# A change to a kernel

A Trainium2 kernel in raw Bass. Each change is traced through the code before it is run; then its result is given, and at the end why.

## The inputs

From the reference program:

~~~python
D_MODEL = 1024
BATCH = 1
SEQ = 256
DEPTH = 2
N_MIXERS = 2
EPS = 1e-6
GLA_HEADS = 4
GLA_DK = D_MODEL // 2 // GLA_HEADS
GLA_DV = D_MODEL // GLA_HEADS
GLA_GATE_RANK = 16
GLA_GATE_NORM = 16.0
GLA_CHUNK = 64
GLA_IN = 2 * GLA_HEADS * GLA_DK + 2 * GLA_HEADS * GLA_DV + GLA_GATE_RANK
MOBA_HEADS = 8
MOBA_HD = D_MODEL // MOBA_HEADS
MOBA_BLOCK = 256
MOBA_TOPK = 3
MOBA_QCHUNK = 64
MOBA_IN = 3 * MOBA_HEADS * MOBA_HD
ROPE_THETA = 10000.0
D_FF = 4 * D_MODEL
N_GLA_LAYERS = (DEPTH + 1) // 2
N_MOBA_LAYERS = DEPTH // 2
kernel_name = "hybrid_gla_moba_adaln_trunk"
_drawn_inputs = setup_inputs
def setup_inputs(seed: int = 0) -> dict:
    key = jax.random.key(seed)
    ks = jax.random.split(key, 20)
    D = D_MODEL
    nrm = lambda k, shape, fan_in: jax.random.normal(k, shape, jnp.float32) * (fan_in ** -0.5)
    x = jax.random.normal(ks[0], (BATCH, SEQ, D), jnp.float32)
    c = jax.random.normal(ks[1], (BATCH, D), jnp.float32)
    positions = jnp.broadcast_to(jnp.arange(SEQ, dtype=jnp.int32), (BATCH, SEQ))
    return {
        "x": x,
        "c": c,
        "positions": positions,
        "ada_w": nrm(ks[2], (DEPTH, D, 6 * D), D),
        "ada_b": 0.01 * jax.random.normal(ks[3], (DEPTH, 6 * D), jnp.float32),
        "norm_mix_g": 1.0 + 0.05 * jax.random.normal(ks[4], (DEPTH, D), jnp.float32),
        "norm_mlp_g": 1.0 + 0.05 * jax.random.normal(ks[5], (DEPTH, D), jnp.float32),
        "gla_w_in": nrm(ks[6], (N_GLA_LAYERS, D, GLA_IN), D),
        "gla_w_gate_up": nrm(ks[7], (N_GLA_LAYERS, GLA_GATE_RANK, GLA_HEADS * GLA_DK), GLA_GATE_RANK),
        "gla_b_gate": 0.01 * jax.random.normal(ks[8], (N_GLA_LAYERS, GLA_HEADS * GLA_DK), jnp.float32),
        "gla_onorm_g": 1.0 + 0.05 * jax.random.normal(ks[9], (N_GLA_LAYERS, GLA_DV), jnp.float32),
        "gla_w_out": nrm(ks[10], (N_GLA_LAYERS, GLA_HEADS * GLA_DV, D), GLA_HEADS * GLA_DV),
        "moba_w_in": nrm(ks[11], (N_MOBA_LAYERS, D, MOBA_IN), D),
        "moba_q_norm_g": 1.0 + 0.05 * jax.random.normal(ks[12], (N_MOBA_LAYERS, MOBA_HD), jnp.float32),
        "moba_k_norm_g": 1.0 + 0.05 * jax.random.normal(ks[13], (N_MOBA_LAYERS, MOBA_HD), jnp.float32),
        "moba_w_out": nrm(ks[14], (N_MOBA_LAYERS, MOBA_HEADS * MOBA_HD, D), MOBA_HEADS * MOBA_HD),
        "mlp_w1": nrm(ks[15], (DEPTH, D, D_FF), D),
        "mlp_w2": nrm(ks[16], (DEPTH, D_FF, D), D_FF),
    }
def setup_inputs(seed=0):
    import zlib
    import numpy as np
    out = dict(_drawn_inputs(seed))
    spreads = {}
    factors = {'gla_b_gate': 8.0, 'moba_q_norm_g': 8.0, 'moba_k_norm_g': 8.0}
    for name, (base, spread) in spreads.items():
        noise = np.random.default_rng([zlib.crc32(name.encode()), seed]).standard_normal(out[name].shape)
        drawn = base * np.exp(spread * noise) if base else spread * noise
        out[name] = __import__('jax').numpy.asarray(drawn.astype(out[name].dtype))
    for name, factor in factors.items():
        out[name] = (out[name] * factor).astype(out[name].dtype)
    return out
~~~

## The kernel

This version passes the check below. Parts that the changes do not touch are left out, as marked.

~~~python
from contextlib import ExitStack
import concourse.bass as bass
from concourse import mybir
F32 = mybir.dt.float32
F32R = mybir.dt.float32r
I32 = mybir.dt.int32
ALU = mybir.AluOpType
ACT = mybir.ActivationFunctionType
X_AXIS = mybir.AxisListType.X
P = 128
TB = 2
COLS = 512
RAW = 4
SPLIT = 4
UNIT = 1024
ADA_ACC = 8
L = 64
EPS = 1e-6
NEG = -1.0e30
MAGIC = 1.5 * 2.0 ** 23
TWO_PI = (6.28125, 0.0019350051879882812, 3.019916050561733e-07)
def trunk_kernel(nc, x_d, c_d, pos_d, ada_w, ada_b, mix_g, mlp_g, gla_in, gla_up, gla_bg, gla_og,
                 gla_out, moba_in, moba_qg, moba_kg, moba_out, w1_d, w2_d, eye_d, keep_d, amask_d,
                 restart_d, invf_d, out_d):
    DEPTH, D = mix_g.shape
    KC = D // P
    SEQ = x_d.shape[1]
    RANK, HDK = gla_up.shape[1:]
    DV = gla_og.shape[1]
    GH = gla_out.shape[1] // DV
    DK = HDK // GH
    NCH = SEQ // L
    HD = moba_qg.shape[1]
# ... lines 34 to 36 left out
    assert (SEQ, D, DK, HD, DV) == (TB * P, 1024, P, P, 256) and D == 2 * COLS and 2 * GH == MH
    MIX_BLOCKS = 8
# ... lines 39 to 48 stand in the diff
        def sb(name, shape, dt=F32):
            return ctx.enter_context(nc.sbuf_tensor(name, shape, dt))
        def sem(name):
            return ctx.enter_context(nc.semaphore(name))
# ... lines 53 to 55 left out
        ada_raw = sb("ada_raw", [P, 2, KC // 2, COLS])
        ada_acc = sb("ada_acc", [P, ADA_ACC, COLS])
        x = sb("x", [P, TB, D])
        a_hi = sb("a_hi", [P, KC, SEQ], F32R)
        a_lo = sb("a_lo", [P, KC, SEQ], F32R)
# ... lines 61 to 63 left out
        eye = sb("eye", [P, P])
# ... lines 65 to 67 left out
        cols = sb("cols", [P, P])
        sel = sb("sel", [P, 1])
        c_act = sb("c_act", [P, KC])
        modc = sb("modc", [P, DEPTH, 4, KC])
        stat = sb("stat", [P, 192])
# ... lines 73 to 80 left out
        trig = sb("trig", [P, 2, TB * HD // 2])
        K1 = 1024
# ... lines 83 to 88 left out
        def area(at, *shape):
            n = 1
            for s in shape:
                n *= s
            assert at + n <= ARENA
            v = arena[:, at:at + n]
            if len(shape) == 2:
                v = v.rearrange("p (a b) -> p a b", a=shape[0])
            elif len(shape) == 3:
                v = v.rearrange("p (a b c) -> p a b c", a=shape[0], b=shape[1])
            return v
        xn = area(0, TB, D)
# ... lines 101 to 120 left out
        restart = area(12 * K1, GH * NCH, L)
# ... lines 122 to 132 left out
        gains = area(12 * K1 + 512, 2, HD)
        turns = area(14 * K1, 2, TB * HD // 2)
        ang = area(14 * K1 + 256, TB * HD // 2)
# ... lines 136 to 142 stand in the diff
        late_acc = area(8 * K1, 4, COLS)
        ada_row = area(13 * K1, 2, COLS)[0:97]
        ps = ctx.enter_context(nc.psum_tensor("ps", [P, 8, COLS], F32))
        S_SS, S_LN, S_R0, S_V, S_B, S_RS = 0, 8, 16, 24, 32, 40
        S_O = 48
        S_B2 = (S_O, 160)
# ... lines 149 to 155 stand in the diff
                                                 sem("pos_cp"))
        tab_in, con_in, mask_in = sem("tab_in"), sem("con_in"), sem("mask_in")
        restart_ok = sem("restart_ok")
        gb_in = [sem(f"gb_in{i}") for i in range(DEPTH)]
        hi_made, lo_made = sem("hi_made"), sem("lo_made")
        unit_used = sem("unit_used")
# ... lines 162 to 168 stand in the diff
        c_in, c_T, c_ok = sem("c_in"), sem("c_T"), sem("c_ok")
        vec_T, vec_ok = sem("vec_T"), sem("vec_ok")
        mod_T, mod_red, mod_ok = sem("mod_T"), sem("mod_red"), sem("mod_ok")
# ... lines 172 to 176 left out
        ss_ok, ln_ok, r0_ok, xn_ok = sem("ss_ok"), sem("ln_ok"), sem("r0_ok"), sem("xn_ok")
        xT_ok, hA_ok, hD_ok = sem("xT_ok"), sem("hA_ok"), sem("hD_ok")
        ahi_ok, a_ok = sem("ahi_ok"), sem("a_ok")
# ... lines 180 to 197 left out
        C_MIX, C_MLP = 0, DEPTH * KC
        C_BG = C_MLP + DEPTH * KC
# ... lines 200 to 206 stand in the diff
        SCORES_AT = [(4, 1), (4, 2), (4, 3), (5, 0), (5, 1), (5, 2), (5, 3), (6, 0)]
        PROBS_AT = [(4, 3), (5, 0), (5, 1), (5, 2), (5, 3), (6, 0), (6, 1), (6, 2)]
# ... lines 209 to 212 left out
        def tile(tb):
            return slice(tb * P, (tb + 1) * P)
# ... lines 215 to 218 left out
        def pair_of(b):
            two = late_acc[:, b - 18:b - 16] if 18 <= b < 22 else ada_acc[:, acc_slot(b):acc_slot(b) + 2]
            return two.rearrange("p a n -> p (a n)")
        def in_bank(n, tb):
            return 4 + 2 * (n % 2) + tb
# ... lines 224 to 240 left out
        def ss_done(i, half):
            return i + 1 if i < TB else TB + 2 * (i - TB) + half + 1
# ... lines 243 to 255 stand in the diff
            def vec(at, n, src):
                nc.gpsimd.dma_start(rows[at:at + n, :], src).then_inc(vec_in, 16)
            nc.gpsimd.dma_start(pos_i[:, :], pos_d[0, :].rearrange("(b p) -> b p", p=P)).then_inc(pos_in, 16)
            vec(C_MIX, DEPTH * KC, mix_g.rearrange("l (k p) -> (l k) p", p=P))
            vec(C_MLP, DEPTH * KC, mlp_g.rearrange("l (k p) -> (l k) p", p=P))
            vec(C_BG, GH, gla_bg[0, :].rearrange("(k p) -> k p", p=P))
            for l in range(DEPTH):
                for s in range(2):
                    vec(C_AB + (2 * l + s) * 2 * KC, 2 * KC,
                        ada_b[l, 3 * s * D:(3 * s + 2) * D].rearrange("(k p) -> k p", p=P))
            nc.gpsimd.memset(glr_w[:, :, :], 0.0).then_inc(pool_set, 1)
# ... lines 267 to 273 stand in the diff
                                    ).then_inc(glr_in, 16)
            for k in range(4):
                nc.gpsimd.dma_start(glr_up[32 * k:32 * k + RANK, :], gla_up[0]).then_inc(glr_in, 16)
            def load(s):
                b, q = 4 + 2 * (s // 4), s % 4
                l, n = b // 12, b % 12
# ... lines 280 to 287 stand in the diff
            for s in range(2, 4 * N_PAIRS_ADA):
                pool.wait_ge(ada_mac, 2 * (s - 1))
                load(s)
                if s == 5:
                    nc.gpsimd.dma_start(amask[:, :], amask_d).then_inc(mask_in, 16)
                    for i in range(2):
                        nc.gpsimd.dma_start(gates[:, i], ada_b[0:1, (3 * i + 2) * D:(3 * i + 3) * D].to_broadcast([P, D])
# ... lines 295 to 307 stand in the diff
                dst = w_raw[:, slot]
                if src.shape[1] == COLS:
                    dst = dst.rearrange("p u (k n) -> p (u k) n", k=2)
                sp.dma_start(dst, src.rearrange("(k p) n -> p k n", p=P)).then_inc(raw_in[slot], 16)
            sp.dma_start(c_rows[:, :], c_d[0, :].rearrange("(k p) -> k p", p=P)).then_inc(c_in, 16)
# ... lines 313 to 321 stand in the diff
                                 ).then_inc(gb_in[l], 16)
            def rotary_in():
                sp.wait_ge(unit_used, mlp_base[0] + 4)
                sp.dma_start(gains[:, 0], moba_qg.to_broadcast([P, HD])).then_inc(tab_in, 16)
                sp.dma_start(gains[:, 1], moba_kg.to_broadcast([P, HD])).then_inc(tab_in, 16)
# ... lines 327 to 335 stand in the diff
                        k = 2 * (n - 6) + d
# ... lines 337 to 346 stand in the diff
            def mlp(l):
                base = mlp_base[l] // 2
                def w1(j, d, m, slot):
                    load_piece(m, slot, w1_d[l, 4 * d * P:4 * (d + 1) * P, bass.ds(j * COLS, COLS)])
# ... lines 351 to 370 left out
            for tb in range(TB):
                for half in range(2):
                    cs = slice(half * COLS, (half + 1) * COLS)
                    sp.wait_ge(x_new, x_done(2 * DEPTH, tb, half))
                    sp.dma_start(out_d[0, tb * P:(tb + 1) * P, cs], x[:, tb, cs]).then_inc(out_sem, 16)
            sp.wait_ge(out_sem, 2 * TB * 16)
        @block.tensor
        def _(pe):
            mm, tr = nc.tensor.matmul, nc.tensor.transpose
            def three(out, hi, lo, slot, wc, first, last):
                mm(out, hi, w_hi[:, slot, wc], start=first, stop=False)
                mm(out, hi, w_lo[:, slot, wc], start=False, stop=False)
                return mm(out, lo, w_hi[:, slot, wc], start=False, stop=last)
# ... lines 384 to 414 left out
            def project(u0, banks, a_wait=None, side={}):
                for u in range(4):
                    pe.wait_ge(lo_made, u0 + u + 1)
                    if a_wait is not None:
                        pe.wait_ge(a_ok, a_wait + u + 1)
# ... lines 420 to 424 left out
                    z.then_inc(unit_used, 1)
                    if u in side:
                        side[u]()
            def project_tiles(u0, banks, a_wait=None, side={}, y_done=False):
                for tb in range(TB):
                    for u in range(4):
                        if tb == 0:
                            pe.wait_ge(lo_made, u0 + u + 1)
                        if a_wait is not None:
                            pe.wait_ge(a_ok, a_wait + 4 * tb + u + 1)
# ... lines 435 to 437 left out
                        if tb == 1:
                            z.then_inc(unit_used, 1)
# ... lines 440 to 450 left out
            def turn_mods(v, bank):
                pe.wait_ge(mod_row_ok, v)
# ... lines 453 to 476 stand in the diff
                pe.wait_ge(ada_mac, 8 * (ada_turn(b) + 1))
                mm(ps[:, bank, :], ones[:, :], ada_acc[:, acc_slot(b)], start=True, stop=True).then_inc(gate_p, 1)
            def turn_norm(v, tb):
                pe.wait_ge(xn_ok, 2 * v + tb + 1)
                if v > 0 and tb == 1:
                    pe.wait_ge(a_ok, A_NORM[v] + 4)
# ... lines 483 to 507 stand in the diff
                for h in (2 * pair, 2 * pair + 1):
                    for k in (2 * h, 2 * h + 1):
                        for tb in range(TB):
                            z = tr(ps[:, 4 + h, (k % 2) * SEQ + tb * P:(k % 2) * SEQ + (tb + 1) * P],
                                   o_tok[:, tb, k * P:(k + 1) * P], eye[:, :])
                    z.then_inc(oT_ok, 1)
            def out_project(side, side2):
                def turn():
                    pe.wait_ge(a_ok, A_OUT[0] + 4)
                    pe.wait_ge(mod_red, 4 + 1)
# ... lines 518 to 602 left out
            def gla():
                def glr():
# ... lines 605 to 609 left out
                def logits():
# ... lines 611 to 655 left out
                def output(pair):
                    pe.wait_ge(st_ok, 3 + pair)
                    for tb in range(TB):
                        for h in (2 * pair, 2 * pair + 1):
                            o = ps[:, 2 * pair + tb, (h % 2) * DV:(h % 2 + 1) * DV]
                            z = mm(o, att[:, tb, h, :], g_v[:, tb, h * DV:(h + 1) * DV], start=True, stop=True)
                            for c in (2 * tb, 2 * tb + 1):
                                if c == 0:
                                    continue
                                q = slice(64 * (c % 2), 64 * (c % 2) + 64)
# ... lines 666 to 702 stand in the diff
                turn_o(0)
# ... lines 704 to 706 left out
            def moba():
                def gate1():
                    pe.wait_ge(a_ok, A_NORM[2] + 8)
# ... lines 710 to 722 left out
                def scores(h):
                    if h == 6:
                        pe.wait_ge(a_ok, A_OUT[1] + 1)
# ... lines 726 to 728 left out
                    bank = 0 if h < 6 else 4
# ... lines 730 to 732 left out
                def turn_p(h):
                    if h == 5:
                        pe.wait_ge(a_ok, A_OUT[1] + 2)
# ... lines 736 to 817 left out
        def _(act):
            A = nc.scalar.activation
            steps = [0]
            def link(ins):
                steps[0] += 1
                ins.then_inc(act_step, 1)
                act.wait_ge(act_step, steps[0])
            def hi(u, c, round_):
# ... lines 826 to 836 left out
                elif isinstance(u, int) and spare_stage(u - 4):
                    act.wait_ge(unit_used, u - 2 * SPLIT + 1)
                elif not (isinstance(u, int) and u < SPLIT):
                    act.wait_ge(unit_used, u - SPLIT + 1)
                dst = unit_hi(u) if v else w_hi[:, c % SPLIT]
                A(dst, w_raw[:, c // 2, c % 2], ACT.Copy).then_inc(hi_made, 1)
            def hi_at(u):
                hi(u, u % 8, u // 8)
            def mod_rows(v, bank):
                act.wait_ge(mod_p, v)
                A(mod_row[:, v % 2], ps[:, bank, :], ACT.Copy).then_inc(mod_row_ok, 1)
            def squares(v, tb):
                i = 2 * v + tb
                at = stat[:, S_SS + i:S_SS + i + 1]
                if v == 0:
                    act.wait_ge(x_in[tb], 16)
                    A(xn[:, tb], x[:, tb], ACT.Square, accum_out=at).then_inc(ss_ok, 1)
                    mean = eps[:, :]
                else:
                    mean = stat[:, S_MS + i:S_MS + i + 1]
                    for half in range(2):
                        cs = slice(half * COLS, (half + 1) * COLS)
                        act.wait_ge(x_new, x_done(v, tb, half))
                        A(xn[:, tb, cs], x[:, tb, cs], ACT.Square, accum_out=at if half else mean).then_inc(ss_ok, 1)
                        if half == 0:
                            act.wait_ge(ss_ok, ss_done(i, 0))
                            A(mean, mean, ACT.Identity, scale=1.0 / D, bias=eps[:, :]).then_inc(ms_ok, 1)
                    act.wait_ge(ms_ok, i - 1)
                act.wait_ge(ss_ok, ss_done(i, 1))
                A(stat[:, S_LN + i:S_LN + i + 1], at, ACT.Ln, scale=1.0 / D, bias=mean).then_inc(ln_ok, 1)
                act.wait_ge(ln_ok, i + 1)
                A(stat[:, S_R0 + i:S_R0 + i + 1], stat[:, S_LN + i:S_LN + i + 1], ACT.Exp, scale=-0.5
                  ).then_inc(r0_ok, 1)
# ... lines 870 to 876 stand in the diff
                    A(hT[:, k, ts], ps[:, bank, at + ts.start:at + ts.stop], ACT.Identity,
                      scale=modc[:, l, 2 * s + 1, k:k + 1], bias=modc[:, l, 2 * s, k:k + 1]).then_inc(hA_ok, 1)
                    act.wait_ge(hA_ok, i0 + q + 1)
# ... lines 880 to 893 stand in the diff
                        bank, at = chunk_at(v, k)
                        z = A(hT[:, k, ts], ps[:, bank, at + ts.start:at + ts.stop], ACT.Identity,
                              scale=modc[:, l, 2 * s + 1, k:k + 1], bias=modc[:, l, 2 * s, k:k + 1])
                    z.then_inc(hA_ok, 1)
                    act.wait_ge(hA_ok, i0 + q + 1)
                    A(a_hi[:, 2 * q:2 * q + 2, ts], hT[:, 2 * q:2 * q + 2, ts], ACT.Copy).then_inc(ahi_ok, 1)
# ... lines 900 to 919 stand in the diff
            def norm(v):
                u0 = (mix_base, mlp_base)[v % 2][v // 2]
# ... lines 922 to 926 left out
                for u in range(6, 8):
                    hi_at(u0 + u)
                modulate_tile(v, 1, range(4))
            def o_hi(l, q):
# ... lines 931 to 937 stand in the diff
                def glr():
                    act.wait_ge(glr_p, 1)
                    A(glrT[:, :], ps[:, 0, 0:SEQ], ACT.Copy).then_inc(glr_ok, 1)
                def softplus():
                    act.wait_ge(z_p, 1)
                    for h in range(GH):
                        if h == 2:
                            act.wait_ge(z_ok, 2)
                        A(g_t[:, h], ps[:, h // 2, (h % 2) * SEQ:(h % 2 + 1) * SEQ], ACT.Abs,
                          bias=cols[:, C_BG + h:C_BG + h + 1]).then_inc(za_ok, 1)
                    act.wait_ge(za_ok, GH)
                    link(A(g_t, g_t, ACT.Exp, scale=-1.0))
                    A(g_t, g_t, ACT.Ln, bias=1.0).then_inc(ez_ok, 1)
                def decays():
                    act.wait_ge(G_ok, 1)
                    A(g_i, g_s, ACT.Exp, scale=-1.0 / 16).then_inc(eG_ok, 1)
                    A(g_t, g_t, ACT.Exp, scale=1.0 / 16).then_inc(eG_ok, 1)
                    A(g_e, g_s, ACT.Exp, scale=1.0 / 16).then_inc(eG_ok, 1)
# ... lines 956 to 960 left out
                def o_squares(pair):
                    act.wait_ge(o_p, pair + 1)
                    for tb in range(TB):
                        for h in (2 * pair, 2 * pair + 1):
                            j = S_O + 4 * tb + h
                            A(o_tok[:, tb, h * DV:(h + 1) * DV],
                              ps[:, 2 * pair + tb, (h % 2) * DV:(h % 2 + 1) * DV],
                              ACT.Square, accum_out=stat[:, j:j + 1]).then_inc(oss_ok, 1)
                def o_root():
                    act.wait_ge(oss_ok, 8)
                    link(A(stat[:, S_O + 8:S_O + 16], stat[:, S_O:S_O + 8], ACT.Ln, scale=1.0 / DV, bias=eps[:, :]))
                    A(stat[:, S_O + 16:S_O + 24], stat[:, S_O + 8:S_O + 16], ACT.Exp, scale=-0.5).then_inc(or0_ok, 1)
# ... lines 973 to 1142 left out
        def _(dve):
            V = nc.vector
            steps, ada_done = [0], [0]
            def link(ins):
                steps[0] += 1
                ins.then_inc(dve_step, 1)
                dve.wait_ge(dve_step, steps[0])
# ... lines 1150 to 1161 left out
            def lo_at(u):
                lo(u, u % 8)
            def ada():
                s = ada_done[0]
                ada_done[0] += 1
                q, acc, raw = s % 4, pair_of(4 + 2 * (s // 4)), ada_pair(s)
                dve.wait_ge(ada_sw_in[s % 2], 16 * (s // 2 + 1))
                for k in range(2):
                    w, c = raw[:, k], c_act[:, 2 * q + k:2 * q + k + 1]
                    if q == 0 and k == 0:
                        z = V.tensor_scalar(acc, w, c, None, ALU.mult)
                    else:
# ... lines 1174 to 1190 stand in the diff
                m = ps[:, bank, :].rearrange("p (q i r) -> p i q r", q=4, i=4)[:, :, :, 0]
                at = C_AB + (4 * l + 2 * s) * KC
                V.tensor_tensor(modc[:, l, 2 * s:2 * s + 2].rearrange("p a (b q) -> p (a b) q", q=4), m,
                                cols[:, at:at + 2 * KC].rearrange("p (i q) -> p i q", q=4), ALU.add
                                ).then_inc(mod_red, 1)
                dve.wait_ge(mod_red, 4 + v)
                g = (C_MLP if s else C_MIX) + l * KC
                m = modc[:, l, 2 * s + 1]
                V.scalar_tensor_tensor(m, m, 1.0, cols[:, g:g + KC], op0=ALU.add, op1=ALU.mult
                                       ).then_inc(mod_ok, 1)
            def gate(i, bank):
# ... lines 1202 to 1204 left out
                V.tensor_tensor(g, ps[:, bank, :], g, ALU.add).then_inc(gate_ok, 1)
# ... lines 1206 to 1210 left out
            def scaled(v, tb):
# ... lines 1212 to 1221 left out
                link(V.scalar_tensor_tensor(b, r0, ms, r0, op0=ALU.mult, op1=ALU.mult))
                link(V.tensor_scalar(b, b, -0.5, 1.5, ALU.mult, ALU.add))
# ... lines 1224 to 1230 stand in the diff
                    dve.wait_ge(xT_ok, i0 + 2 * (q // 2) + 2)
                    V.tensor_scalar(hT[:, k, ts], ps[:, bank, at + ts.start:at + ts.stop],
                                    modc[:, l, 2 * s + 1, k:k + 1], modc[:, l, 2 * s, k:k + 1],
                                    ALU.mult, ALU.add).then_inc(hD_ok, 1)
                for q in quarters:
                    odd(q)
                for q in quarters:
                    if before is not None:
                        before(q)
                    a_low(a0 + q, q, hT[:, 2 * q:2 * q + 2, ts], ts)
            def first_norm():
                for tb in range(TB):
                    scaled(0, tb)
# ... lines 1244 to 1266 stand in the diff
            def norm(v):
                l, s = v // 2, v % 2
                u0 = (mix_base, mlp_base)[s][l]
# ... lines 1270 to 1276 left out
                dve.wait_ge(unit_used, u0)
# ... lines 1278 to 1287 left out
            def a_low(i, q, src, ts):
                dve.wait_ge(ahi_ok, i + 1)
                V.tensor_tensor(a_lo[:, 2 * q:2 * q + 2, ts], src, a_hi[:, 2 * q:2 * q + 2, ts].bitcast(F32),
                                ALU.subtract).then_inc(a_ok, 1)
# ... lines 1292 to 1294 left out
            def residual(mlp_, s, half, tb, between=None):
# ... lines 1296 to 1300 left out
                V.tensor_tensor(x[:, tb, cs], x[:, tb, cs], t, ALU.add).then_inc(x_new, 1)
# ... lines 1302 to 1312 left out
            def gla():
                def logits():
# ... lines 1315 to 1411 left out
            def moba():
# ... lines 1413 to 1423 left out
                def rotate(n):
                    t = tab[:, 1 - n % 2, 1].rearrange("p (a s d) -> p a s d", a=TB, s=2)
                    for tb in range(TB):
                        src = b_tok[n % 2][:, tb].rearrange("p (h s d) -> p h s d", h=4, s=2)
# ... lines 1428 to 1492 left out
            def mlp(l):
# ... lines 1494 to 1539 left out
                if l + 1 == DEPTH:
                    dve.wait_ge(y_ok, 8)
# ... lines 1542 to 1553 stand in the diff
                link(z)
# ... lines 1555 to 1570 stand in the diff
                dve.wait_ge(sc_ok, 1)
                dve.wait_ge(tab_in, 32)
                H2 = HD // 2
# ... lines 1574 to 1584 left out
            V.memset(ones[:, :], 1.0).then_inc(set_up, 1)
            link(V.memset(sel[:, :], 0.0))
# ... lines 1587 to 1593 stand in the diff
                    gla()
# ... lines 1595 to 1610 left out
    after = i[:, None] <= i[None, :]
# ... lines 1612 to 1633 left out
~~~

## The check

Each version is built for the chip and then run in the instruction-level simulator with its race detector on. The run must end, and the outputs must be finite and agree with the reference within bounds. A version can fail by a data race, a semaphore race, a deadlock, NaN or inf, wrong values, a read of memory that it has not written, or a refusal by the build. The simulator fills memory that was never written with NaN and refuses most reads of bytes that still belong to an earlier tile.

## Change 1, to the kernel above

~~~diff
--- before.py
+++ after.py
@@ -39,10 +39,7 @@
     mix_base = [l * 4 * (MIX_BLOCKS + 2 * NJ) for l in range(DEPTH)]
     mlp_base = [b + 4 * MIX_BLOCKS for b in mix_base]
     MIX_IN = [[1, 0, 2, 3, 4, 5], [2, 0, 3, 1, 4, 5]]
-    FIRST = [(0, 0), (0, 1), (1, 0), (1, 1), (0, 2), (0, 3), (1, 2), (1, 3)]
-    FIRST_DONE = [6, 8]
     mix_w = [(gla_in[0], gla_out[0]), (moba_in[0], moba_out[0])]
-    ADA_PE = [0, 2, 1, 3]
     ADA_STEPS = [2, 4, 3, 4, 3, 4, 2]
     ctx = ExitStack()
     with ctx:
@@ -136,7 +133,10 @@
         inv_f = area(14 * K1 + 384, HD // 2)
         pos_f = area(12 * K1, P)[0:TB]
         c_rows = area(2 * K1, P)[0:KC]
-        ada_pre = [area((4 + 2 * i) * K1, KC // 2, COLS) for i in range(4)]
+        def quarter(q):
+            if q in (1, 2):
+                return area(4 * q * K1, 2, KC, 2 * P)
+            return ada_raw.rearrange("p s k (a n) -> p s (k a) n", a=2)
         mod_row = area(2 * K1, 2, COLS)
         spare_hi = {v: spare[:, (0 if v == 2 else 2):(4 if v == 2 else 6)] for v in (1, 2, 3)}
         spare_lo = {v: spare[:, (4 if v == 2 else 6):(8 if v == 2 else 10)] for v in (1, 2, 3)}
@@ -149,7 +149,6 @@
         S_MX = 112
         S_MS = 180
         raw_in = [sem(f"raw_in{i}") for i in range(RAW)]
-        ada_in = [sem(f"ada_in{i}") for i in range(2)]
         vec_in, glr_in, out_sem = sem("vec_in"), sem("glr_in"), sem("out_sem")
         x_in = [sem(f"x_in{i}") for i in range(TB)]
         ang_in, pos_in, pos_ok, pos_T, pos_cp = (sem("ang_in"), sem("pos_in"), sem("pos_ok"), sem("pos_T"),
@@ -162,7 +161,7 @@
         ada_mac = sem("ada_mac")
         set_up, pool_set = sem("set_up"), sem("pool_set")
         ada_sw_in = [sem(f"ada_sw_in{i}") for i in range(2)]
-        ada_pre_in = [sem(f"ada_pre_in{i}") for i in range(4)]
+        quarter_in = [sem(f"quarter_in{q}") for q in range(4)]
         ada_pe = sem("ada_pe")
         row_ok = sem("row_ok")
         col_T = sem("col_T")
@@ -200,7 +199,7 @@
         C_AB = C_BG + GH
         N_ROWS = C_AB + DEPTH * 4 * KC
         N_VEC = 3 + 2 * DEPTH
-        ADA_FIRST = ADA_PE
+        ROW_BANK, COL_BANK = (6, 0, 0, 0), (7, 1, 1, 1)
         SETS_SILU_SIN, SETS_LN_EXP = "silu_and_others", "natural_log_exp_and_others"
         def ada_turn(b):
             return b // 2 - 2
@@ -243,13 +242,14 @@
         def x_done(v, tb, half):
             return 4 * (v - 1) + 2 * tb + half + 1
         def chunk_at(v, k):
+            if v == 0:
+                return (k, 0) if k < 4 else (2 + k % 2, (k - 4) // 2 * SEQ)
             return norm_bank(v) + 2 * (k // 4) + k % 2, ((k % 4) // 2) * SEQ
         block = ctx.enter_context(nc.Block())
         def ada_pair(s):
             return ada_raw[:, s % 2].rearrange("p (k a) n -> p k (a n)", k=2)
-        def ada_part(b, half):
-            l, n = b // 12, b % 12
-            src = ada_w[l, half * 4 * P:(half + 1) * 4 * P, n * COLS:(n + 1) * COLS]
+        def ada_quarter(q, vec):
+            src = ada_w[0, :, vec * D + 2 * q * P:vec * D + 2 * (q + 1) * P]
             return src.rearrange("(k p) n -> p k n", p=P)
         @block.gpsimd
         def _(pool):
@@ -267,7 +267,7 @@
             nc.gpsimd.memset(glr_up[:, :], 0.0).then_inc(pool_set, 1)
             pool.wait_ge(pool_set, 2)
             nc.gpsimd.dma_start(inv_f[:, :], invf_d.to_broadcast([P, HD // 2])).then_inc(ang_in, 16)
-            pool.wait_ge(ada_pe, 6)
+            pool.wait_ge(ada_pe, 3)
             with nc.allow_non_contiguous_dma(reason="sixteen columns"):
                 nc.gpsimd.dma_start(glr_w[:, :, 0:RANK],
                                     gla_in[0, :, gla_in.shape[2] - RANK:].rearrange("(k p) n -> p k n", p=P)
@@ -280,8 +280,8 @@
                 src = ada_w[l, q * 2 * P:(q + 1) * 2 * P, n * COLS:(n + 2) * COLS]
                 nc.gpsimd.dma_start(ada_pair(s), src.rearrange("(k p) n -> p k n", p=P)
                                     ).then_inc(ada_sw_in[s % 2], 16)
+            pool.wait_ge(ada_pe, 4)
             for s in range(2):
-                pool.wait_ge(ada_pe, 6 + s + 1)
                 load(s)
             nc.gpsimd.dma_start(keep[:, :], keep_d).then_inc(con_in, 16)
             nc.gpsimd.dma_start(onorm[:, :], gla_og.to_broadcast([P, DV])).then_inc(con_in, 16)
@@ -295,13 +295,11 @@
                                             ).then_inc(gb_in[0], 16)
         @block.sync
         def _(sp):
-            def load_ada(b, half):
-                if b == 3:
-                    sp.wait_ge(ada_pe, half + 1)
-                sp.dma_start(ada_raw[:, half], ada_part(b, half)).then_inc(ada_in[half], 16)
-            def load_pre(i, b):
-                for half in range(2):
-                    sp.dma_start(ada_pre[2 * i + half], ada_part(b, half)).then_inc(ada_pre_in[2 * i + half], 16)
+            def load_quarter(q):
+                if q == 3:
+                    sp.wait_ge(ada_pe, 1)
+                for vec in range(2):
+                    sp.dma_start(quarter(q)[:, vec], ada_quarter(q, vec)).then_inc(quarter_in[q], 16)
             def load_piece(m, slot, src):
                 if not (isinstance(m, int) and m < RAW):
                     sp.wait_ge(lo_made, 2 * (m - RAW) + 2)
@@ -313,9 +311,6 @@
             sp.dma_start(eye[:, :], eye_d).then_inc(c_in, 16)
             for tb in range(TB):
                 sp.dma_start(x[:, tb], x_d[0, tb * P:(tb + 1) * P, :]).then_inc(x_in[tb], 16)
-            for half in range(2):
-                load_ada(0, half)
-            load_pre(0, 2)
             def gate_biases(l):
                 for s in range(2):
                     sp.dma_start(gates[:, s], ada_b[l:l + 1, (3 * s + 2) * D:(3 * s + 3) * D].to_broadcast([P, D])
@@ -327,9 +322,11 @@
             def mixer(l):
                 w_in, w_out = mix_w[l]
                 order = [(n, d) for n in range(MIX_BLOCKS) for d in range(2)]
-                if l == 0:
-                    order[1:3] = [(1, 0), (0, 1)]
                 for i, (n, d) in enumerate(order):
+                    if l == 0 and i < 4:
+                        load_quarter(i)
+                        load_piece(i, i, w_in[2 * i * P:2 * (i + 1) * P, 0:D])
+                        continue
                     w, c0 = (w_in, MIX_IN[l][n] * COLS) if n < 6 else (w_out, (n - 6) * COLS)
                     m = mix_base[l] // 2 + i
                     if l == 1 and n >= 6:
@@ -337,10 +334,6 @@
                         load_piece(m, m % RAW, w[2 * k * P:2 * (k + 1) * P, :])
                     else:
                         load_piece(m, m % RAW, w[4 * d * P:4 * (d + 1) * P, c0:c0 + COLS])
-                    if l == 0 and i == 1:
-                        load_pre(1, 1)
-                        for half in range(2):
-                            load_ada(3, half)
                     if l == 1 and (n, d) == (1, 1):
                         sp.wait_ge(x_new, x_done(2, 1, 1))
                         gate_biases(1)
@@ -453,24 +446,17 @@
                 for q in range(4):
                     z = tr(ps[:, bank, q * P:(q + 1) * P], mod_row[:, v % 2, q * P:(q + 1) * P], eye[:, :])
                 z.then_inc(mod_T, 1)
-            def ada_rows(b, half, bank):
-                if b in (0, 3):
-                    raw = ada_raw[:, half]
-                    pe.wait_ge(ada_in[half], 16 if b == 0 else 32)
-                elif b < 4:
-                    raw = ada_pre[2 * (2 - b) + half]
-                    pe.wait_ge(ada_pre_in[2 * (2 - b) + half], 16)
-                else:
-                    raw = ada_raw[:, half]
-                    pe.wait_ge(ada_sw_in[half], 16 * (b - 3))
-                for k in range(4):
-                    z = mm(ps[32 * k:32 * k + 1, bank, :], c_act[:, 4 * half + k:4 * half + k + 1], raw[:, k],
-                           start=half == 0, stop=half == 1)
+            def ada_rows(q):
+                pe.wait_ge(quarter_in[q], 32)
+                for k in range(KC):
+                    j = 32 * (k % 4)
+                    z = mm(ps[j:j + 1, ROW_BANK[q], :], c_act[:, k:k + 1], quarter(q)[:, :, k, :],
+                           start=k < 4, stop=k >= 4)
                 z.then_inc(ada_pe, 1)
-            def ada_cols(i, bank, c0=0):
-                pe.wait_ge(row_ok, i + 1)
-                for q in range(4):
-                    z = mm(ps[:, bank, c0 + q:c0 + q + 1], ada_row[:, i % 2, q * P:(q + 1) * P],
+            def ada_cols(q):
+                pe.wait_ge(row_ok, q + 1)
+                for i in range(4):
+                    z = mm(ps[:, COL_BANK[q], i:i + 1], ada_row[:, q % 2, i * P:(i + 1) * P],
                            sel[0:97, :], start=True, stop=True)
                 z.then_inc(col_T, 1)
             def fin_gate(b, bank):
@@ -483,25 +469,28 @@
                 for k in range(KC):
                     bank, at = chunk_at(v, k)
                     z = tr(ps[:, bank, at + tb * P:at + (tb + 1) * P], xn[:, tb, k * P:(k + 1) * P], eye[:, :])
-                    if (v > 0 or tb == TB - 1) and k % 4 >= 2:
+                    if k % 4 >= 2:
                         z.then_inc(xT_ok, 1)
+            def first_turn(group):
+                if group == 1:
+                    pe.wait_ge(a_ok, 2)
+                for tb in range(TB):
+                    pe.wait_ge(xn_ok, tb + 1)
+                    for k in range(4 * group, 4 * group + 4):
+                        bank, at = chunk_at(0, k)
+                        z = tr(ps[:, bank, at + tb * P:at + (tb + 1) * P], xn[:, tb, k * P:(k + 1) * P], eye[:, :])
+                        if tb == TB - 1 and k % 4 >= 2:
+                            z.then_inc(xT_ok, 1)
             def first_norm():
-                for tb in range(TB):
-                    turn_norm(0, tb)
+                first_turn(0)
                 pe.wait_ge(c_ok, 1)
                 pe.wait_ge(pos_ok, 1)
                 tr(ps[:, 4, KC:KC + TB], pos_f[:, :], eye[0:TB, 0:TB]).then_inc(pos_T, 1)
                 pe.wait_ge(set_up, 3)
-                for half in range(2):
-                    ada_rows(0, half, 6)
+                ada_rows(0)
                 pe.wait_ge(vec_in, 16 * N_VEC)
                 tr(ps[:, 5, 0:N_ROWS], rows[0:N_ROWS, :], eye[0:N_ROWS, 0:N_ROWS]).then_inc(vec_T, 1)
-                ada_rows(2, 0, 7)
-                pe.wait_ge(pos_cp, 1)
-                ada_cols(0, 4)
-                ada_rows(2, 1, 7)
-                pe.wait_ge(vec_ok, 1)
-                ada_cols(1, 5)
+                ada_cols(0)
             def turn_o(pair):
                 pe.wait_ge(in_out, 10 + 2 * pair)
                 pe.wait_ge(ot_ok, pair + 1)
@@ -666,37 +655,30 @@
                                 z = mm(o[q], q_dec[:, h, c * L:(c + 1) * L], state[c][:, h, :],
                                        start=False, stop=True, skip_group_check=True)
                     z.then_inc(o_p, 1)
-                def second_rows(i):
-                    pe.wait_ge(a_ok, 2)
-                    for half in range(2):
-                        ada_rows(ADA_FIRST[i], half, i - 2)
-                def second_cols(i):
-                    ada_cols(i, i - 2)
                 def first_blocks(sides):
-                    for s, (n, u) in enumerate(FIRST):
+                    pe.wait_ge(vec_ok, 1)
+                    pe.wait_ge(pos_cp, 1)
+                    pe.wait_ge(mod_red, 1)
+                    for s in range(KC):
                         pe.wait_ge(lo_made, mix_base[0] + s + 1)
-                        if n == 0:
-                            pe.wait_ge(a_ok, u + 1)
-                        if (n, u) == (0, 2):
-                            pe.wait_ge(mod_red, 4)
-                        for k in range(2):
+                        pe.wait_ge(a_ok, s // 2 + 1)
+                        for n in range(2):
                             for tb in range(TB):
-                                z = three(ps[:, in_bank(n, tb), :], a_hi[:, 2 * u + k, tile(tb)],
-                                          a_lo[:, 2 * u + k, tile(tb)], s % SPLIT, slice(k * COLS, (k + 1) * COLS),
-                                          u == 0 and k == 0, u == 3 and k == 1)
-                            if (s, k) in sides:
-                                sides[s, k]()
-                        z.then_inc(unit_used, 1)
-                        if (s, 2) in sides:
-                            sides[s, 2]()
+                                z = three(ps[:, in_bank(n, tb), :], a_hi[:, s, tile(tb)], a_lo[:, s, tile(tb)],
+                                          s % SPLIT, slice((1 - n) * COLS, (2 - n) * COLS), s == 0, s == KC - 1)
+                            if n == 1:
+                                z.then_inc(unit_used, 1)
+                            if (s, n) in sides:
+                                sides[s, n]()
                 sides = [None, None,
                          {0: turn_k, 1: turn_q, 3: turn_tail},
                          {0: scores, 2: lambda: update(0), 3: lambda: update(1)},
                          {0: lambda: update(2), 1: lambda: update(3), 2: lambda: output(0), 3: lambda: output(1)},
                          {}]
-                pe.wait_ge(mod_red, 2)
-                first_blocks({(0, 2): lambda: second_rows(2), (1, 2): lambda: (second_cols(2), second_rows(3)),
-                              (2, 0): lambda: second_cols(3), (5, 2): glr, (6, 2): logits})
+                first_blocks({(0, 1): lambda: ada_rows(1), (1, 0): lambda: ada_cols(1),
+                              (2, 1): lambda: (first_turn(1), ada_rows(2)), (3, 0): lambda: ada_cols(2),
+                              (4, 1): lambda: ada_rows(3), (5, 0): lambda: ada_cols(3),
+                              (6, 1): glr, (7, 1): logits})
                 for n in range(2, 6):
                     pe.wait_ge(in_out, 2 * (n - 1))
                     project(mix_base[0] + 4 * n, (in_bank(n, 0), in_bank(n, 1)), None, sides[n])
@@ -870,7 +852,7 @@
             def modulate(v, ts, i0, quarters=range(4)):
                 l, s = v // 2, v % 2
                 for q in quarters:
-                    act.wait_ge(mod_ok, 2 + v if v else 1 + q // 2)
+                    act.wait_ge(mod_ok, 1 + q)
                     act.wait_ge(xT_ok, i0 + 2 * (q // 2) + 1)
                     k = 2 * q
                     bank, at = chunk_at(v, k)
@@ -880,14 +862,14 @@
                     act.wait_ge(hD_ok, i0 + q + 1)
                     A(a_hi[:, k:k + 2, ts], hT[:, k:k + 2, ts], ACT.Copy).then_inc(ahi_ok, 1)
             def ada_out(i):
-                act.wait_ge(ada_pe, 2 * i + 2)
+                act.wait_ge(ada_pe, i + 1)
                 if i >= 2:
                     act.wait_ge(col_T, i - 1)
-                A(ada_row[:, i % 2], ps[0:97, (6, 7, 0, 1)[i], :], ACT.Copy).then_inc(row_ok, 1)
+                A(ada_row[:, i % 2], ps[0:97, ROW_BANK[i], :], ACT.Copy).then_inc(row_ok, 1)
             def modulate_tile(v, tb, quarters):
                 l, s = v // 2, v % 2
                 i0, ts = N_PAIRS[v] + 4 * tb, tile(tb)
-                act.wait_ge(mod_ok, 2 + v)
+                act.wait_ge(mod_ok, 4 + v)
                 for q in quarters:
                     act.wait_ge(xT_ok, i0 + 2 * (q // 2) + 2)
                     for k in (2 * q, 2 * q + 1):
@@ -900,20 +882,11 @@
             def first_norm():
                 for tb in range(TB):
                     squares(0, tb)
-                for i in range(2):
-                    ada_out(i)
-                for q in range(2):
-                    hi_at(q)
+                for q in range(4):
+                    ada_out(q)
+                    hi_at(2 * q)
                     modulate(0, slice(0, SEQ), 0, (q,))
-                for u in range(2, 4):
-                    hi_at(u)
-                for i in range(2, 4):
-                    ada_out(i)
-                for q in range(2, 4):
-                    modulate(0, slice(0, SEQ), 0, (q,))
-                    hi_at(2 + q)
-                for u in range(6, 8):
-                    hi_at(u)
+                    hi_at(2 * q + 1)
             def spare_units(v):
                 for u in range(4):
                     hi_at((mix_base, mlp_base)[v % 2][v // 2] + u)
@@ -931,7 +904,7 @@
                 act.wait_ge(oT_ok, 4 * l + q + 1)
                 A(a_hi[:, 2 * q:2 * q + 2], ps[:, 4 + q, :], ACT.Copy).then_inc(ahi_ok, 1)
             def read_in(l, n, dst, func=ACT.Copy):
-                act.wait_ge(unit_used, FIRST_DONE[n] if l == 0 and n < 2 else mix_base[l] + 4 * n + 4)
+                act.wait_ge(unit_used, KC if l == 0 and n < 2 else mix_base[l] + 4 * n + 4)
                 for tb in range(TB):
                     A(dst[tb], ps[:, in_bank(n, tb), :], func).then_inc(in_out, 1)
             def gla():
@@ -1174,17 +1147,17 @@
                         dve.wait_ge(ada_mac, 2 * s + k)
                         z = V.scalar_tensor_tensor(acc, w, c, acc, op0=ALU.mult, op1=ALU.add)
                     z.then_inc(ada_mac, 1)
-            def first_mods(i, b, bank):
-                vec, h = b // 2, slice(4 * (b % 2), 4 * (b % 2) + 4)
-                m = modc[:, 0, vec, h]
-                dve.wait_ge(col_T, i + 1)
-                at = C_AB + vec * KC + h.start
-                V.tensor_tensor(m, ps[:, bank, 0:4], cols[:, at:at + 4], ALU.add).then_inc(mod_red, 1)
-                if vec == 1:
-                    dve.wait_ge(mod_red, i + 1)
-                    g = C_MIX + h.start
-                    V.scalar_tensor_tensor(m, m, 1.0, cols[:, g:g + 4], op0=ALU.add, op1=ALU.mult
-                                           ).then_inc(mod_ok, 1)
+            def first_mods(q):
+                two = slice(2 * q, 2 * q + 2)
+                m = modc[:, 0, 0:2, two]
+                dve.wait_ge(col_T, q + 1)
+                V.tensor_tensor(m, ps[:, COL_BANK[q], 0:4].rearrange("p (s k) -> p s k", s=2),
+                                cols[:, C_AB:C_AB + 2 * KC].rearrange("p (s k) -> p s k", s=2)[:, :, two], ALU.add
+                                ).then_inc(mod_red, 1)
+                dve.wait_ge(mod_red, q + 1)
+                m = modc[:, 0, 1, two]
+                g = C_MIX + 2 * q
+                V.scalar_tensor_tensor(m, m, 1.0, cols[:, g:g + 2], op0=ALU.add, op1=ALU.mult).then_inc(mod_ok, 1)
             def mods(v, bank):
                 l, s = v // 2, v % 2
                 dve.wait_ge(mod_T, v)
@@ -1224,7 +1197,7 @@
                 V.tensor_scalar(xn[:, tb], x[:, tb], r0, b, ALU.mult, ALU.mult).then_inc(xn_ok, 1)
             def modulate(v, ts, i0, a0, quarters=range(4), before=None):
                 l, s = v // 2, v % 2
-                dve.wait_ge(mod_ok, 2 + v if v else 1 + quarters[0] // 2)
+                dve.wait_ge(mod_ok, 1 + quarters[0])
                 def odd(q):
                     k = 2 * q + 1
                     bank, at = chunk_at(v, k)
@@ -1244,23 +1217,22 @@
                     if tb == 0:
                         dve.wait_ge(pos_in, 16)
                         V.tensor_copy(pos_f[:, :], pos_i[:, :]).then_inc(pos_ok, 1)
-                angles()
+                positions()
                 dve.wait_ge(vec_T, 1)
                 V.tensor_copy(cols[:, 0:N_ROWS], ps[:, 5, 0:N_ROWS]).then_inc(vec_ok, 1)
                 dve.wait_ge(vec_ok, 1)
-                for i in range(2):
-                    first_mods(i, ADA_FIRST[i], 4 + i)
-                modulate(0, slice(0, SEQ), 0, 0, range(2), lo_at)
-                V.memset(restart[:, :, :], 1.0).then_inc(restart_ok, 1)
-                dve.wait_ge(restart_ok, 1)
-                V.memset(restart[:, :, 0:1], 0.0).then_inc(restart_ok, 1)
-                for u in range(2, 4):
-                    lo_at(u)
-                for i in range(2, 4):
-                    first_mods(i, ADA_FIRST[i], i - 2)
-                modulate(0, slice(0, SEQ), 0, 0, range(2, 4), lambda q: lo_at(4) if q == 3 else None)
-                for u in range(5, 8):
-                    lo_at(u)
+                for q in range(4):
+                    first_mods(q)
+                    modulate(0, slice(0, SEQ), 0, 0, (q,), lambda q: lo_at(2 * q))
+                    lo_at(2 * q + 1)
+                    if q == 0:
+                        angles()
+                    elif q == 1:
+                        turned()
+                    elif q == 2:
+                        V.memset(restart[:, :, :], 1.0).then_inc(restart_ok, 1)
+                        dve.wait_ge(restart_ok, 1)
+                        V.memset(restart[:, :, 0:1], 0.0).then_inc(restart_ok, 1)
             def spare_units(v, us=range(4)):
                 for u in us:
                     lo_at((mix_base, mlp_base)[v % 2][v // 2] + u)
@@ -1542,12 +1514,18 @@
                     residual(1, 1, 0, 1)
                     dve.wait_ge(unit_used, base + 8 * NJ)
                     residual(1, 1, 1, 1)
+            pos, H2 = stat[:, 188:190], HD // 2
+            def positions():
+                dve.wait_ge(pos_T, 1)
+                V.tensor_copy(pos, ps[:, 4, KC:KC + TB]).then_inc(pos_cp, 1)
+            def reduced(src):
+                link(V.tensor_scalar(turns, turns, MAGIC, None, ALU.add))
+                link(V.tensor_scalar(turns, turns, -MAGIC, None, ALU.add))
+                for part in TWO_PI:
+                    link(V.scalar_tensor_tensor(trig[:, :, :], turns, -part, src, op0=ALU.mult, op1=ALU.add))
+                    src = trig[:, :, :]
             def angles():
-                H2 = HD // 2
                 dve.wait_ge(ang_in, 16)
-                dve.wait_ge(pos_T, 1)
-                pos = stat[:, 188:190]
-                V.tensor_copy(pos, ps[:, 4, KC:KC + TB]).then_inc(pos_cp, 1)
                 dve.wait_ge(pos_cp, 1)
                 for tb in range(TB):
                     z = V.tensor_scalar(ang[:, tb * H2:(tb + 1) * H2], inv_f[:, :], pos[:, tb:tb + 1], None, ALU.mult)
@@ -1555,16 +1533,11 @@
                 for i, turn in enumerate((0.0, 0.25)):
                     z = V.tensor_scalar(turns[:, i], ang, 1.0 / (2.0 * 3.141592653589793), turn, ALU.mult, ALU.add)
                 link(z)
-                src = ang[:, None, :].to_broadcast([P, 2, TB * H2])
-                for again in range(2):
-                    link(V.tensor_scalar(turns, turns, MAGIC, None, ALU.add))
-                    link(V.tensor_scalar(turns, turns, -MAGIC, None, ALU.add))
-                    for part in TWO_PI:
-                        link(V.scalar_tensor_tensor(trig[:, :, :], turns, -part, src, op0=ALU.mult, op1=ALU.add))
-                        src = trig[:, :, :]
-                    if not again:
-                        link(V.tensor_scalar(trig[:, 1], trig[:, 1], 1.5707963267948966, None, ALU.add))
-                        link(V.tensor_scalar(turns, trig[:, :, :], 1.0 / (2.0 * 3.141592653589793), None, ALU.mult))
+                reduced(ang[:, None, :].to_broadcast([P, 2, TB * H2]))
+            def turned():
+                link(V.tensor_scalar(trig[:, 1], trig[:, 1], 1.5707963267948966, None, ALU.add))
+                link(V.tensor_scalar(turns, trig[:, :, :], 1.0 / (2.0 * 3.141592653589793), None, ALU.mult))
+                reduced(trig[:, :, :])
                 V.tensor_scalar(trig[:, :, :], trig[:, :, :], 3.1415925, -3.1415925, ALU.min, ALU.max
                                 ).then_inc(sc_arg, 1)
             def tables():
@@ -1587,7 +1560,8 @@
             for k in range(4):
                 z = V.memset(sel[32 * k:32 * k + 1, :], 1.0)
             z.then_inc(set_up, 1)
-            V.memset(ps[:, 6:8, :], 0.0).then_inc(set_up, 1)
+            V.memset(ps[:, 0, SEQ:], 0.0)
+            V.memset(ps[:, 6, :], 0.0).then_inc(set_up, 1)
             first_norm()
             for l in range(DEPTH):
                 if l == 0:
~~~

### Trace

**1. The diff in order.**
- Constants: `FIRST`, `FIRST_DONE`, `ADA_PE` go. `quarter(q)` replaces `ada_pre`: arena 4K..8K (q=1), 8K..12K (q=2), `ada_raw` (q=0, 3).
- Semaphores: `ada_in`, `ada_pre_in` go; `quarter_in[4]` comes. `ROW_BANK=(6,0,0,0)`, `COL_BANK=(7,1,1,1)`.
- `chunk_at(0,k)`: banks 0-3, with chunks 4-7 in banks 2 and 3 again.
- Pool: thresholds `ada_pe` 3 and 4.
- SP: quarter and piece loads alternate; the first four pieces are 256 rows by 1024 columns.
- PE: `ada_rows`, `ada_cols`, `first_turn`, new `first_blocks` and sides.
- ACT: `mod_ok`, `ada_pe`, `unit_used` thresholds, new `first_norm`.
- DVE: `first_mods(q)`, split angles, new order, two memsets (bank 0 upper half, bank 6).

**2. Quarter layout.** `area(4*q*K1, 2, KC, 2*P)` holds 4096 elements, the old 4K..12K span in total. For q=0 and 3, `"p s k (a n) -> p s (k a) n"` gives [P,2,8,256]. The source is [1024,256] viewed as [P,8,256]; shapes match. Each quarter gets two DMAs on its own semaphore and PE waits for 32, the full total. Overwriting `ada_raw` for q=3 waits `ada_pe` 1, after `ada_rows(0)`. Pool's pair loads wait `ada_pe` 4, after `ada_rows(3)`. Both reuses are ordered.

**3. Row arithmetic.** `j = 32 * (k % 4)`: k=0..3 start partitions 0, 32, 64, 96; k=4..7 add to them. Each quadrant sees one start then one add, so no start clears a live partial; the Trainium skill's PSUM page puts clearing at bank by quadrant. The moving operand `quarter(q)[:, :, k, :]` is [P,2,256], 512 values against a [1,512] output. Sizes agree and 512 fp32 is one bank; whether the builder objects to unequal rank is not decided by a printed line.
Columns i=0,1 are shift chunks 2q, 2q+1; i=2,3 scale chunks. `first_mods` reads them as `(s k)` with the same order, and the bias at `C_AB` as two groups of 8. The values are right.

**4. Unwritten partitions in rows.** `ada_out` reads `ps[0:97, bank, :]`, though only four partitions hold sums. Bank 6 is memset. Bank 0 columns 0..255 hold chunk 0's transposes on all 128 partitions, and columns 256..511 come from the new memset. Can that memset, which has no increment, escape? It precedes the `set_up` increment and all `xn_ok` increments on DVE, a strict FIFO queue, and PE waits on both. The three earlier `sel` memsets likewise rely on `z.then_inc`; moreover `link` waits occur before `xn_ok`. Every byte is finite and `sel` zeroes the extras. Bank 7 needs no memset, since `ada_cols` writes all 128 partitions of its four columns.

**5. Chunk banks and `xT_ok`.** `first_turn(0)` at tb=1 increments after k=2 and k=3: 1, 2. ACT q=0 reads bank 0 after 1; DVE reads bank 1 after 2; q=1 reads banks 2 and 3 after the same counts. `first_turn(1)` waits `a_ok` 2. Does that cover both readers? `a_low` needs `ahi_ok`, whose instruction waits `hA_ok` and `hD_ok`; yes. Then k=6 gives 3 and k=7 gives 4. At 3, the last bank 2 write is complete, so ACT q=2 and q=3 are free of PE in bank 2. DVE waits for 4 before bank 3. Total 4, as before.

**6. Banks 0 and 1 in rotation.** `ada_rows(1)` follows step s=0, which waited `a_ok` 1: chunks 0 and 1 are read. `ada_cols(1)` waits `row_ok` 2, so bank 0 is free for `ada_rows(2)`. `ada_cols(2)` at (3,0) follows `a_ok` 2, hence `first_mods(1)` has read bank 1. `ada_cols(3)` at (5,0) follows `a_ok` 3. `ada_row` slot 0 is rewritten at i=2 after `col_T` 1, slot 1 at i=3 after 2.

**7. Banks 4-7 for the projections.** Before step 0 PE waits `vec_ok` (bank 5), `pos_cp` (bank 4), `mod_red` 1 (bank 7), and passed `row_ok` 1 (bank 6). Unit s is chunk s, all 1024 columns. `MIX_IN[0]` begins 1, 0, so n=0 takes 512..1023: `slice((1-n)*COLS, ...)` agrees. `unit_used` reaches 8, matching `read_in`.

**8. Is there a cycle?** s=0: DVE does `odd(0)`, `lo(0)`, `a_low(0)`; ACT's copy needs `hD_ok` 1, already raised by `odd`, before `lo`. s=0 completes, `ada_rows(1)` runs, ACT after `hi(1)` gives `row_ok` 2, `ada_cols(1)` gives `col_T` 2. s=2: `lo_made` 3 and `a_ok` 2 come from q=1; then the second turn. s=4: `hi(4)` waits `unit_used` 1, long met. s=7: `hi(7)` waits 4. `glr` at (6,1) follows `a_ok` 4 and needs DMAs released at `ada_pe` 3, raised at s=2. `logits` at (7,1) follows the eighth `unit_used`, so even an ACT reading blocks before `glr` is not blocked. No cycle appears.

**9. Delayed angles.** Could ACT wait `sc_arg` before its `first_norm`? In the former code `sc_arg` already followed `scaled(0, ...)`, which needs ACT's squares, and `first_norm` itself has no such wait. The later production is therefore not behind that ACT wait. `turned` starts with `trig` already linked; the second `reduced` uses `trig` as before. `restart` overwrites `pos_f` after `pos_T`.

**10. Later transposes and hidden aliases.** `xn` now lives until s=2, while `hT` quarters 0, 1 are written. If `hT` shared `xn`, the v>0 path, whose tb=1 transposes wait for tile 0's `a_ok`, would need a late `xn` write; disjoint storage is much likelier. `hT`'s address is left out, as is any overlap with 4K..8K.

**11. `mod_ok` totals.** v=0 now gives 4, and `modulate_tile` moves from 2+v to 4+v. `mod_red` remains 4, so `4 + v` holds. `modulate` loses its v>0 form: is it called there? The visible later call is `modulate_tile(v, 1, range(4))`; lines 922-926 and 1278-1287 are left out. A call with v>0 would wait too little, but no printed line makes one.

**12. Forecast.** No printed line gives a fault. The riskiest new access is `ada_rows(1)` writing bank 0 over chunk 0, closed by `pe.wait_ge(a_ok, s // 2 + 1)` at s=0. Remaining doubts are the hidden `hT` address, hidden `modulate` calls and the three-dimensional moving operand. A pass is expected.

Verdict before the run: it passes the check (chance of passing: 77 in 100).

### Result

The version passed the check. It also gave the right result on a Trainium2 chip.

## Why change 1 passed

A near version read memory that it had not written, or went out of bounds:

~~~text
RuntimeError: Attempt to read data for psum tensor ps (id: 1) accessed memory that's partially uninitialized
~~~

From that version to this one:

~~~diff
--- before.py
+++ after.py
@@ -1561,5 +1561,6 @@
                 z = V.memset(sel[32 * k:32 * k + 1, :], 1.0)
             z.then_inc(set_up, 1)
-            V.memset(ps[:, 6:8, :], 0.0).then_inc(set_up, 1)
+            V.memset(ps[:, 0, SEQ:], 0.0)
+            V.memset(ps[:, 6, :], 0.0).then_inc(set_up, 1)
             first_norm()
             for l in range(DEPTH):
~~~

The place most easily broken is the evacuation of the row sums. `ada_out` reads `ps[0:97, ROW_BANK[i], :]`, 97 partitions by 512 columns, while `ada_rows(q)` writes only partitions 0, 32, 64 and 96. With `ROW_BANK` equal to `(6, 0, 0, 0)`, the other 93 partitions of banks 6 and 0 need a writer.

In bank 0, `first_turn(0)` puts the transposes of chunk 0 on all 128 partitions, but only in columns 0 to 255, because `chunk_at(0, 0)` is `(0, 0)` and two tiles of 128 follow. Columns 256 to 511 get their bytes from `V.memset(ps[:, 0, SEQ:], 0.0)`, and bank 6 from the memset after it.

The near version had `V.memset(ps[:, 6:8, :], 0.0)` instead. It cleared bank 7, which `ada_cols(0)` writes only in four columns that are then the only ones read, and left the upper half of bank 0 unwritten outside the four row partitions. Its message, that psum tensor `ps` was "partially uninitialized", names no instruction; in the printed code `ada_out(1)` is the first read of columns 256 to 511 of bank 0, since `modulate` for quarter 0 reads only columns 0 to 255.

The rule comes from the check and the message: a read such as `ada_out`'s must find every byte written. The first memset has no increment; it stands ahead of later DVE work whose `xn_ok` PE awaits before touching bank 0.

The trace in hindsight. Step 4 decided it: it found the partitions that the row sums leave unwritten, the 256 columns the transposes fill and the memset that fills the rest.

Step 4 is right that the three earlier `sel` memsets rely on the last one's increment, and that `link` waits occur before `xn_ok`: `scaled` links its scalar work ahead of that increment.

Steps 10 and 11 rested on left-out lines; step 2 and step 3 on shapes. The pass settles that the three-dimensional moving operand builds, and that no hidden alias or `modulate` call failed here.

To carry over. When row sums that occupy only a few partitions move to another PSUM bank, and a wider read evacuates them, list who writes every other partition and column of that read in the new bank, and move the clearing memset with them.
